# A change to a kernel

A Trainium2 kernel in Tile. Each change is traced through the code before it is run; then its result is given, and at the end why.

## The inputs

From the reference program:

~~~python
D_MODEL = 2048
BATCH = 1
SEQ = 256
DEPTH = 2
D_CONV = D_MODEL // 2
CONV_WIDTH = 31
D_POOL = D_MODEL // 2
POOL_WINDOWS = (2, 4, 8, 16)
POOL_GROUP = D_POOL // len(POOL_WINDOWS)
D_SHORT = D_MODEL
SHORT_WIDTH = 3
D_FF = -(-8 * D_MODEL // (3 * 256)) * 256
N_EVEN = (DEPTH + 1) // 2
N_ODD = DEPTH // 2
EPS = 1e-6
kernel_name = 'hybrid_conformer_pool_shortconv_block'
_drawn_inputs = setup_inputs
def setup_inputs(seed: int = 0) -> dict:
    key = jax.random.key(seed)
    ks = jax.random.split(key, 20)
    d = D_MODEL
    x = jax.random.normal(ks[0], (BATCH, SEQ, d), jnp.float32)
    mix_norm_e = 1.0 + 0.02 * jax.random.normal(ks[1], (N_EVEN, d), jnp.float32)
    w_in_e = _normal(ks[2], (N_EVEN, d, 2 * D_CONV + D_POOL), d)
    conv_w_e = _normal(ks[3], (N_EVEN, CONV_WIDTH, D_CONV), CONV_WIDTH)
    conv_b_e = 0.02 * jax.random.normal(ks[4], (N_EVEN, D_CONV), jnp.float32)
    ln_g_e = 1.0 + 0.02 * jax.random.normal(ks[5], (N_EVEN, D_CONV), jnp.float32)
    ln_b_e = 0.02 * jax.random.normal(ks[6], (N_EVEN, D_CONV), jnp.float32)
    w_pool_e = _normal(ks[7], (N_EVEN, len(POOL_WINDOWS), POOL_GROUP, POOL_GROUP), POOL_GROUP)
    pool_scale_e = 1.0 + 0.02 * jax.random.normal(ks[8], (N_EVEN, D_POOL), jnp.float32)
    w_out_e = _normal(ks[9], (N_EVEN, D_CONV + D_POOL, d), D_CONV + D_POOL)
    mix_norm_o = 1.0 + 0.02 * jax.random.normal(ks[10], (N_ODD, d), jnp.float32)
    w_in_o = _normal(ks[11], (N_ODD, d, 3 * D_SHORT), d)
    conv_w_o = _normal(ks[12], (N_ODD, SHORT_WIDTH, D_SHORT), SHORT_WIDTH)
    w_out_o = _normal(ks[13], (N_ODD, D_SHORT, d), D_SHORT)
    ffn_norm = 1.0 + 0.02 * jax.random.normal(ks[14], (DEPTH, d), jnp.float32)
    w_gate = _normal(ks[15], (DEPTH, d, D_FF), d)
    w_up = _normal(ks[16], (DEPTH, d, D_FF), d)
    w_down = _normal(ks[17], (DEPTH, D_FF, d), D_FF)
    final_norm = 1.0 + 0.02 * jax.random.normal(ks[18], (d,), jnp.float32)
    return {'x': x, 'mix_norm_e': mix_norm_e, 'w_in_e': w_in_e, 'conv_w_e': conv_w_e,
            'conv_b_e': conv_b_e, 'ln_g_e': ln_g_e, 'ln_b_e': ln_b_e, 'w_pool_e': w_pool_e,
            'pool_scale_e': pool_scale_e, 'w_out_e': w_out_e, 'mix_norm_o': mix_norm_o,
            'w_in_o': w_in_o, 'conv_w_o': conv_w_o, 'w_out_o': w_out_o, 'ffn_norm': ffn_norm,
            'w_gate': w_gate, 'w_up': w_up, 'w_down': w_down, 'final_norm': final_norm}
def setup_inputs(seed=0):
    import zlib
    import numpy as np
    out = dict(_drawn_inputs(seed))
    spreads = {}
    factors = {'mix_norm_e': 2.921,
     'ln_g_e': 19.951,
     'ln_b_e': 21.259,
     'pool_scale_e': 4.055,
     'mix_norm_o': 2.696,
     'ffn_norm': 2.831,
     'final_norm': 8.082,
     'conv_b_e': 4.981}
    for name, (base, spread) in spreads.items():
        noise = np.random.default_rng([zlib.crc32(name.encode()), seed]).standard_normal(out[name].shape)
        drawn = base * np.exp(spread * noise) if base else spread * noise
        out[name] = __import__('jax').numpy.asarray(drawn.astype(out[name].dtype))
    for name, factor in factors.items():
        out[name] = (out[name] * factor).astype(out[name].dtype)
    return out
~~~

## The kernel

This version passes the check below.

~~~python
from collections import deque
from contextlib import ExitStack, nullcontext
from functools import partial
import numpy as np
import concourse.bass as bass
import concourse.tile as tile
from concourse import mybir
from concourse._compat import with_exitstack
F32 = mybir.dt.float32
F32R = mybir.dt.float32r
AF = mybir.ActivationFunctionType
ALU = mybir.AluOpType
PSUM = bass.MemoryType.PSUM
P = 128
T = 256
D = 2048
NC = D // P
DC = 1024
NA = DC // P
FF = 5632
NF = FF // P
NH = NF // 2
CW = 31
SW = 3
EPS = 1e-6
WINDOWS = (2, 4, 8, 16)
M0_ORDER = (
    ("pool", 3), ("conv", 2), ("conv", 3), ("pool", 2), ("conv", 4), ("conv", 5), ("pool", 1),
    ("pool", 0), ("conv", 6), ("conv", 7),
)
POOL_ORDER = [i for kind, i in M0_ORDER if kind == "pool"]
POOL_CHUNKS = [2 * g + j for g in POOL_ORDER for j in range(2)]
VECS = {}
_at = 0
for _name, _n in (
    ("mix_norm_e", NC), ("mix_norm_o", NC), ("ffn_norm0", NC), ("ffn_norm1", NC),
    ("final_norm", NC), ("conv_b", NA), ("ln_g", NA), ("ln_b", NA), ("pool_scale", NA),
    ("conv_w_e", NA * CW), ("conv_w_o", NC * SW), ("identity", P),
):
    VECS[_name] = _at
    _at += _n
NVEC = _at
SECTIONS = ((1, 7), (2, 2), (2, 4), (2, 3), (2, 3), (2, 3))
SIZES = [2 * g + p for g, p in SECTIONS]
FIRST = [sum(SIZES[:i]) for i in range(len(SIZES))]
SLOT_A = max(SIZES[0::2])
SLOTS = SLOT_A + max(SIZES[1::2])
LEAD = (96,) + (0,) * len(SECTIONS)
FORMS_AT, REST_AT = 28, 70
TAIL = (0,) * (len(SECTIONS) - 1) + (30, 0)
FORMS = ("M1", "M2", "M3", "M7", "M5", "M6", "M4")
SUB_OF = {"M1": (0, 0), "M3": (1, 0), "M2": (1, 512), "M5": (2, 0), "M7": (2, 512), "M6": (3, 0), "M4": (3, 512)}
SUB_FIRST = (0, 2, 6, 10)
STEPS = 14
RUN = 14
GROUP_STEPS = 4 * STEPS
def section_order(i):
    g, p = SECTIONS[i]
    return list(range(2 * g, 2 * g + p)) + list(range(2 * g))
def window_counts(w):
    blocks = 0
    if w < len(SECTIONS):
        blocks += SECTIONS[w][1] * 2 * NC
    if w:
        blocks += SIZES[w - 1] * NC
    steps = SECTIONS[w][0] * GROUP_STEPS if w < len(SECTIONS) else 0
    return blocks, steps
def merged(w):
    blocks, steps = window_counts(w)
    inner = blocks - LEAD[w] - TAIL[w]
    kinds = [0] * LEAD[w]
    done = 0
    for b in range(inner + 1):
        upto = steps if b == inner else steps * b // inner // RUN * RUN
        kinds += [1] * (upto - done)
        done = upto
        if b < inner:
            kinds.append(0)
    return kinds + [0] * TAIL[w]
WINDOW_KINDS = [merged(w) for w in range(len(SECTIONS) + 1)]
M0_BLOCKS = 24 * NC + 16 + NC * NC
M1_BLOCKS = 48 * NC + NC * NC
KINDS = [0] * M0_BLOCKS
for _w in WINDOW_KINDS:
    KINDS += _w
KINDS += [0] * M1_BLOCKS
for _w in WINDOW_KINDS:
    KINDS += _w
P_AT = [t for t, kind in enumerate(KINDS) if not kind]
S_AT = [t for t, kind in enumerate(KINDS) if kind]
N_P = len(P_AT)
X_CHUNKS = [1] + [2] * 7 + [1]
def x_of(u):
    return X_CHUNKS[u] if u < len(X_CHUNKS) else 0
def p_units():
    sizes = [4 * n for n in X_CHUNKS]
    while sum(sizes) < N_P:
        sizes.append(min(16, N_P - sum(sizes)))
    at = 0
    for n in sizes:
        yield P_AT[at], "P", at, n
        at += n
PIECE = 8
UNITS = sorted([*p_units(), *((S_AT[i], "S", i // STEPS, 16) for i in range(0, len(S_AT), STEPS))])
UNITS = [(t, kind, at, n + 2 * x_of(u)) for u, (t, kind, at, n) in enumerate(UNITS)]
UNIT_AT = [sum(u[3] for u in UNITS[:i]) for i in range(len(UNITS))]
N_BLOCKS = sum(u[3] for u in UNITS)
def all_pieces():
    for u, (t, kind, at, n) in enumerate(UNITS):
        if kind == "P":
            x = 2 * x_of(u)
            for o in range(0, n - x, PIECE):
                yield P_AT[at + o], u, ("P", at + o), (x + o, min(PIECE, n - x - o))
        else:
            for sub, first in enumerate(SUB_FIRST):
                yield S_AT[at * STEPS + first], u, ("S", at, sub), sub
PIECES = sorted(all_pieces(), key=lambda x: x[0])
REST_AT0 = 3
LOOK = 3
LOOK_M0 = 4
AHEAD = 2
WARM = 12
KEEP = 8
XS_AT = 112
Y_AT = 16
CAT_AT = 80
SF_AT = 68
S_SHIFT = 12
W_ROOM = PIECE * P + 64
SPARE_AT = 56
SPARE = range(0, M0_BLOCKS - 64)
POOL_SPLIT = range(72, 24 * NC + 16 + 7 * NC + 8)
PRODUCTS = range(2, CW, 2)
PACE = {"dve": 3.2, "ln": 3.0, "wait": 1.0, "now": 0.0, "form": 6.0}
@with_exitstack
def block_kernel(ctx: ExitStack, tc: tile.TileContext, xT: bass.AP, xtok: bass.AP, vec: bass.AP, wall: bass.AP, out: bass.AP):
    nc = tc.nc
    const = ctx.enter_context(tc.tile_pool(name="const", bufs=1))
    act = ctx.enter_context(tc.tile_pool(name="act", bufs=1))
    wst = ctx.enter_context(tc.tile_pool(name="wst", bufs=4))
    whl = ctx.enter_context(tc.tile_pool(name="whl", bufs=5))
    tmp = ctx.enter_context(tc.tile_pool(name="tmp", bufs=2))
    ps_st = ctx.enter_context(tc.tile_pool(name="ps_st", bufs=1, space=PSUM))
    banks = {}
    loaded, ready = {}, {}
    cursor = {"token": 0, "piece": 0, "P": 0, "S": 0}
    relief = []
    def new_acc(shape=(P, T), name="acc"):
        return banks["acc"].tile(list(shape), F32, name=name, tag="acc")
    def fetch(u):
        if u < len(UNITS) and u not in loaded:
            n, off = UNITS[u][3], UNIT_AT[u] * P * P
            loaded[u] = w = wst.tile([P, 16 * P], F32, name="w")
            state_pe["dma"] = nc.sync.dma_start(w[:, : n * P], wall[off : off + n * P * P].rearrange("(p f) -> p f", p=P)).ins
    def halves_of(src, at, n, engine, spare=False):
        if spare:
            hi, lo = (banks["spare"].tile([P, W_ROOM], F32R, name=x)[:, SPARE_AT : SPARE_AT + n] for x in ("hi", "lo"))
        else:
            hi, lo = (whl.tile([P, W_ROOM], F32R, name=x)[:, at : at + n] for x in ("hi", "lo"))
        nc.scalar.copy(hi, src)
        engine.tensor_tensor(out=lo, in0=src, in1=hi, op=ALU.subtract)
        return hi, lo
    def prepare(i):
        if i >= len(PIECES):
            return
        _, u, key, what = PIECES[i]
        if key in ready:
            return
        fetch(u)
        w = loaded[u]
        if key[0] == "P":
            o, n = what
            for j in range(x_of(u)):
                norm.scale(sum(X_CHUNKS[:u]) + j, w[:, j * T : (j + 1) * T])
            engine = nc.vector
            if key[1] in POOL_SPLIT:
                if relief:
                    relief.pop()
                else:
                    engine = nc.gpsimd
            ready[key] = halves_of(w[:, o * P : (o + n) * P], 0, n * P, engine, key[1] in SPARE and i % 6 == 5)
            return
        lo, n = ((0, 512), (1024, 1024), (0, 1024), (1024, 1024))[what]
        ready[key] = halves_of(w[:, lo : lo + n], S_SHIFT, n, nc.vector)
        if what == 0:
            nc.vector.tensor_tensor(out=w[:, :1024], in0=w[:, 512:1536], in1=w[:, :1024], op=ALU.subtract)
        if what == 1:
            nc.vector.tensor_tensor(out=w[:, 1024:1536], in0=w[:, 1024:1536], in1=w[:, :512], op=ALU.subtract)
            nc.vector.tensor_tensor(out=w[:, 1536:], in0=w[:, 1024:1536], in1=w[:, 1536:], op=ALU.subtract)
    def advance():
        t, i = cursor["token"], cursor["piece"]
        while i < len(PIECES) and PIECES[i][0] <= t:
            i += 1
        look = LOOK_M0 if t < M0_BLOCKS else LOOK
        for j in range(cursor["piece"], i + look):
            prepare(j)
        if i + look <= len(PIECES):
            for u in range(PIECES[i + look - 1][1] + 1, PIECES[i + look - 1][1] + AHEAD):
                fetch(u)
        cursor["token"], cursor["piece"] = t + 1, i
    def next_block():
        assert KINDS[cursor["token"]] == 0
        advance()
        b = cursor["P"]
        cursor["P"] = b + 1
        at = max(k[1] for k in ready if k[0] == "P" and k[1] <= b)
        hi, lo = ready[("P", at)]
        for k in [k for k in ready if k[0] == "P" and k[1] < at]:
            ready.pop(k)
        o = (b - at) * P
        return hi[:, o : o + P], lo[:, o : o + P]
    def next_step():
        assert KINDS[cursor["token"]] == 1
        advance()
        i = cursor["S"]
        cursor["S"] = i + 1
        unit, step = divmod(i, STEPS)
        form, j = FORMS[step // 2], step % 2
        sub, at = SUB_OF[form]
        if step == 0:
            for k in [k for k in ready if k[0] == "S" and k[1] < unit]:
                ready.pop(k)
        hi, lo = (x[:, at + 256 * j : at + 256 * j + 256] for x in ready["S", unit, sub])
        return unit % 4, form, j, hi, lo
    queues = {name: deque() for name in ("dve", "ln", "wait")}
    credit = dict.fromkeys(queues, 0.0)
    def later(name, cost, *steps):
        queues[name].extend((cost, step) for step in steps)
    def tick():
        for name, q in queues.items():
            credit[name] = credit[name] + 1.0 if q else 0.0
            while q and credit[name] >= PACE[q[0][0]]:
                cost, step = q.popleft()
                credit[name] -= PACE[cost]
                step()
    def drain():
        while any(queues.values()):
            for q in queues.values():
                if q:
                    q.popleft()[1]()
    def product(acc, hi, lo, x, first, last):
        nc.tensor.matmul(acc, hi, x[:, :T], start=first, stop=False)
        nc.tensor.matmul(acc, hi, x[:, T:], start=False, stop=False)
        state_pe["last"] = nc.tensor.matmul(acc, lo, x[:, :T], start=False, stop=last).ins
    def matmul_chunks(xs, ks, n=1, behind=None, accs=None):
        accs = accs or [new_acc() for _ in range(n)]
        for i, k in enumerate(ks):
            first, last = i == 0, i == len(ks) - 1
            for acc in accs:
                hi, lo = next_block()
                product(acc, hi, lo, xs[:, k, :], first, last)
                tick()
            if behind is not None:
                behind(k)
        return accs
    phase = [None]
    state_pe = {}
    def split(dst, src, scale=None):
        if scale is None:
            nc.scalar.copy(dst[:, :T], src)
            nc.vector.tensor_tensor(out=dst[:, T:], in0=src, in1=dst[:, :T], op=ALU.subtract)
        else:
            nc.scalar.activation(dst[:, :T], src, AF.Copy, scale=scale)
            nc.vector.scalar_tensor_tensor(out=dst[:, T:], in0=src, scalar=scale, in1=dst[:, :T], op0=ALU.mult, op1=ALU.subtract)
    v = const.tile([P, NVEC], F32, name="v")
    def col(name, i):
        return v[:, VECS[name] + i : VECS[name] + i + 1]
    identity = v[:, VECS["identity"] :]
    h = act.tile([P, NC, T], F32, name="h")
    xs_room = act.tile([P, NC * 2 * T + 64], F32R, name="xs")
    def moving(room, at, n):
        return room[:, at // 4 : at // 4 + n * 2 * T].rearrange("p (c t) -> p c t", c=n)
    ones = const.tile([P, P], F32, name="ones")
    nc.gpsimd.memset(ones, 1.0)
    idle = ps_st.tile([P, P], F32, name="idle", tag="st")
    for _ in range(WARM):
        nc.tensor.matmul(idle, ones, ones, start=True, stop=True)
    eps = const.tile([P, 1], F32, name="eps")
    nc.gpsimd.memset(eps, EPS)
    warm = const.tile([P, 1], F32, name="warm")
    nc.scalar.activation(warm, ones[:, :1], AF.Sqrt)
    corr = const.tile([P, 4, 2, 16], F32, name="corr")
    nc.gpsimd.memset(corr, 1.0)
    for g, w in enumerate(WINDOWS):
        for t in range(w - 1):
            nc.gpsimd.memset(corr[:, g, :, t : t + 1], w / (t + 1))
    def rsqrt_of(*totals, scale, halves=False, st=None, keep=None):
        small = ps_st.tile([P, 8], F32, name="st", tag="st")
        if st is None:
            st = small[:, :2]
        for i, x in enumerate(totals):
            for j in range(2):
                mm = nc.tensor.matmul(st[:, j : j + 1], x[:, j * P : (j + 1) * P], ones[:, :1], start=i == j == 0, stop=i == len(totals) - 1, skip_group_check=True)
        if halves:
            idle = new_acc((P, P), "idle")
            with tc.issue_after(mm.ins):
                for _ in range(KEEP):
                    nc.tensor.matmul(idle, ones, ones, start=True, stop=True)
        return spread_over(small, st, scale, halves, keep)
    def spread_over(small, st, scale, halves=False, keep=None):
        var, root, e = (small[:, 2 * i : 2 * i + 2] for i in range(1, 4))
        y, yy = (tmp.tile([P, 2], F32, name=n, bufs=1) for n in ("inv", "inv2"))
        state_pe["root"] = nc.scalar.activation(root, st, AF.Sqrt, scale=scale, bias=eps).ins
        nc.vector.tensor_scalar(out=var, in0=st, scalar1=scale, scalar2=EPS, op0=ALU.mult, op1=ALU.add)
        nc.vector.reciprocal(y, root)
        nc.vector.tensor_tensor(out=yy, in0=y, in1=y, op=ALU.mult)
        nc.vector.tensor_tensor(out=e, in0=var, in1=yy, op=ALU.mult)
        nc.vector.tensor_scalar(out=e, in0=e, scalar1=-0.5, scalar2=1.5, op0=ALU.mult, op1=ALU.add)
        nc.vector.tensor_tensor(out=e, in0=e, in1=y, op=ALU.mult)
        if keep is not None:
            nc.vector.tensor_copy(out=keep, in_=e)
        diag = tmp.tile([P, T], F32, name="diag", tag="sq")
        spread = [new_acc((P, P), "half") for _ in range(2)] if halves else None
        for j in range(2):
            nc.vector.tensor_tensor(out=diag[:, j * P : (j + 1) * P], in0=identity, in1=e[:, j : j + 1].broadcast_to([P, P]), op=ALU.mult)
            if halves:
                nc.tensor.matmul(spread[j], ones, diag[:, j * P : (j + 1) * P], start=True, stop=True)
        if halves:
            return spread
        return partial(over_features, diag)
    def over_features(x):
        st = ps_st.tile([P, T], F32, name="st", tag="st")
        nc.tensor.matmul(st, ones, x, start=True, stop=True)
        return st
    class Norm:
        def __init__(self, gain, at=0, final=False):
            self.gain, self.final = gain, final
            self.xs = moving(xs_room, at, NC)
            self.sums = []
        def add(self, c):
            self.scale(c)
            self.square(c)
            if self.final:
                nc.scalar.activation(h[:, c, :], h[:, c, :], AF.Copy, scale=col(self.gain, c))
                if c == NC - 2:
                    nc.scalar.activation(warm, self.sums[0][:, :1], AF.Sqrt)
        def scale(self, c, src=None):
            if not self.final:
                split(self.xs[:, c, :], h[:, c, :] if src is None else src, col(self.gain, c))
        def square(self, c):
            if c == 0:
                self.sums.append(tmp.tile([P, T], F32, name="sumsq", bufs=1))
                nc.scalar.activation(self.sums[0], h[:, c, :], AF.Square)
                return
            sq = tmp.tile([P, T], F32, name="sq")
            nc.scalar.activation(sq, h[:, c, :], AF.Square)
            if c < NC - 1:
                nc.gpsimd.tensor_tensor(out=self.sums[0], in0=self.sums[0], in1=sq, op=ALU.add)
            else:
                self.sums.append(sq)
        def rstd(self, sums=None, keep=None, behind=False):
            spread = rsqrt_of(*self.sums, scale=1.0 / D, st=sums, keep=keep)
            def rest():
                with tc.issue_after(state_pe["last"]) if behind else nullcontext():
                    st = spread()
                r = tmp.tile([P, T], F32, name="rstd", bufs=1)
                nc.vector.tensor_copy(out=r, in_=st)
                return r
            return rest if behind else rest()
    def project(src, ks, norm=None):
        for n in range(NC):
            (acc,) = matmul_chunks(src, ks)
            nc.vector.tensor_tensor(out=h[:, n, :], in0=acc, in1=h[:, n, :], op=ALU.add)
            if norm is not None:
                norm.add(n)
    def scaled(acc, r, name):
        pool, tag, bufs = phase[0]
        s = pool.tile([P, T], F32, name=name, tag=tag or name, bufs=bufs)
        nc.vector.tensor_tensor(out=s, in0=acc, in1=r, op=ALU.mult)
        return s
    norm = Norm("mix_norm_e", XS_AT)
    xs = norm.xs
    nc.sync.dma_start(v[:, :NC], vec[:, :NC])
    def behind_weights(dst, src):
        with tc.issue_after(state_pe["dma"]):
            nc.sync.dma_start(dst, src)
    def loads_behind(k):
        if k == 1:
            behind_weights(v[:, NC:], vec[:, NC:])
        if k in (0, 4):
            j = k // 4
            rows = x0_pool.tile([P, D], F32, name="rows")
            behind_weights(rows, xtok[:, j, :])
            nc.scalar.activation(rows, rows, AF.Square, accum_out=rowsq[:, j : j + 1])
    x0 = ctx.enter_context(ExitStack())
    x0_pool = x0.enter_context(tc.tile_pool(name="x0", bufs=1))
    rowsq = const.tile([P, 2], F32, name="rowsq")
    every = range(NC)
    with tc.tile_pool(name="ps0", bufs=5, space=PSUM) as ps0, tc.tile_pool(name="m0", bufs=1) as m0, tc.tile_pool(name="ps_side", bufs=2, space=PSUM) as ps_side:
        phase[0] = m0, None, 2
        banks["acc"] = ps0
        banks["spare"] = m0
        pad = CW - 1
        a_in = m0.tile([P, NA, pad + T], F32, name="a_in")
        nc.gpsimd.memset(a_in[:, :, :pad], 0.0)
        conv = m0.tile([P, NA, T], F32, name="conv")
        cat = moving(m0.tile([P, NA * 2 * T + 128], F32R, name="cat"), CAT_AT, NA)
        total = m0.tile([P, 2, T], F32, name="total")
        sides, prods, state = {}, {}, {}
        def pair(x):
            return x.unsqueeze(1).broadcast_to([P, 2, T])
        def tap(c, k):
            if k == 0:
                sides[c] = ps_side.tile([P, 2, T], F32, name="side")
            if k + 1 in PRODUCTS:
                prods[c, k + 1] = m0.tile([P, 2, T], F32, name="prod", bufs=3)
            side = sides[c]
            for j in range(2):
                if k + 1 in PRODUCTS:
                    nc.scalar.activation(prods[c, k + 1][:, j, :], a_in[:, c + j, k + 1 : k + 1 + T], AF.Copy, scale=col("conv_w_e", (c + j) * CW + k + 1))
                src, wt, dst = a_in[:, c + j, k : k + T], col("conv_w_e", (c + j) * CW + k), side[:, j, :]
                if k == 0:
                    nc.vector.tensor_scalar(out=dst, in0=src, scalar1=wt, scalar2=col("conv_b", c + j), op0=ALU.mult, op1=ALU.add)
                elif k not in PRODUCTS:
                    nc.vector.scalar_tensor_tensor(out=dst, in0=src, scalar=wt, in1=dst, op0=ALU.mult, op1=ALU.add)
            if k in PRODUCTS:
                nc.vector.tensor_tensor(out=side, in0=side, in1=prods.pop((c, k)), op=ALU.add)
        def convolved(c):
            side = sides.pop(c)
            if c == NA - 2:
                nc.vector.tensor_tensor(out=conv[:, c:, :], in0=side, in1=pair(state["mean"]), op=ALU.subtract)
                later("ln", "now", ln_shift)
                later("ln", "ln", ln_squares, ln_rstd, *(partial(ln_out, c) for c in range(0, NA, 2)))
                return
            nc.scalar.copy(conv[:, c : c + 2, :], side)
            if c:
                nc.vector.tensor_tensor(out=total, in0=side, in1=total if c > 2 else conv[:, :2, :], op=ALU.add)
            if c == NA - 4:
                later("ln", "ln", ln_mean, *(partial(ln_center, c) for c in range(0, NA - 2, 2)))
        def convolve(c):
            later("dve", "dve", *(partial(tap, c, k) for k in range(CW)))
            later("dve", "now", partial(convolved, c))
        def ln_mean():
            state["st"] = st = ps_st.tile([P, 2 * T], F32, name="st", tag="st")
            for j in range(2):
                nc.tensor.matmul(st[:, :T], ones, total[:, j, :], start=j == 0, stop=j == 1)
            state["mean"] = mean = m0.tile([P, T], F32, name="mean", bufs=1)
            nc.scalar.activation(mean, st[:, :T], AF.Copy, scale=1.0 / (DC - 2 * P))
            nc.scalar.activation(st[:, T:], st[:, :T], AF.Copy, scale=1.0 / (DC - 2 * P))
        def ln_center(c):
            cc = conv[:, c : c + 2, :]
            nc.vector.tensor_tensor(out=cc, in0=cc, in1=pair(state["st"][:, T:]), op=ALU.subtract)
            if c == 0:
                nc.scalar.activation(total, cc, AF.Square)
            else:
                sq = m0.tile([P, 2, T], F32, name="pm", bufs=2)
                nc.scalar.activation(sq, cc, AF.Square)
                nc.gpsimd.tensor_tensor(out=total, in0=total, in1=sq, op=ALU.add)
            if c == NA - 4:
                nc.gpsimd.tensor_tensor(out=total[:, 0, :], in0=total[:, 0, :], in1=total[:, 1, :], op=ALU.add)
        def per_token(dst, x, first, last):
            for j in range(2):
                nc.tensor.matmul(dst[:, j : j + 1], x[:, j * P : (j + 1) * P], ones[:, :1], start=first and j == 0, stop=last, skip_group_check=True)
        def ln_shift():
            rest = m0.tile([P, T], F32, name="rest", bufs=1)
            nc.vector.tensor_tensor(out=rest, in0=conv[:, NA - 2, :], in1=conv[:, NA - 1, :], op=ALU.add)
            state["st"] = st = ps_st.tile([P, 2 * T], F32, name="st", tag="st")
            nc.scalar.activation(rest, rest, AF.Copy, scale=1.0 / DC)
            nc.tensor.matmul(st[:, T:], ones, rest, start=True, stop=True)
            per_token(st[:, 8:10], rest, True, True)
        def ln_squares():
            sq = m0.tile([P, 2, T], F32, name="pm", bufs=2)
            nc.scalar.activation(sq, conv[:, NA - 2 :, :], AF.Square)
            nc.vector.tensor_tensor(out=sq[:, 0, :], in0=sq[:, 0, :], in1=sq[:, 1, :], op=ALU.add)
            st = state["st"]
            per_token(st[:, :2], total[:, 0, :], True, False)
            per_token(st[:, :2], sq[:, 0, :], False, True)
            shift = tmp.tile([P, 2], F32, name="var", bufs=1)
            nc.vector.tensor_copy(out=shift, in_=st[:, 8:10])
            nc.vector.tensor_tensor(out=shift, in0=st[:, 8:10], in1=shift, op=ALU.mult)
            nc.vector.scalar_tensor_tensor(out=st[:, :2], in0=st[:, :2], scalar=1.0 / DC, in1=shift, op0=ALU.mult, op1=ALU.subtract)
            for c in range(0, NA, 2):
                cc = conv[:, c : c + 2, :]
                nc.vector.tensor_tensor(out=cc, in0=cc, in1=pair(st[:, T:]), op=ALU.subtract)
        def ln_rstd():
            st = state["st"]
            state["rstd"] = spread_over(st, st[:, :2], 1.0)()
        def ln_out(c):
            cc = conv[:, c : c + 2, :]
            nc.vector.tensor_tensor(out=cc, in0=cc, in1=pair(state["rstd"]), op=ALU.mult)
            for j in range(2):
                nc.scalar.activation(conv[:, c + j, :], conv[:, c + j, :], AF.Silu, scale=col("ln_g", c + j), bias=col("ln_b", c + j))
            dst = cat[:, c : c + 2, :]
            nc.scalar.copy(dst[:, :, :T], cc)
            nc.vector.tensor_tensor(out=dst[:, :, T:], in0=cc, in1=dst[:, :, :T], op=ALU.subtract)
        def gated(acc_v, acc_g, c):
            gate = scaled(acc_g, r, "gate")
            nc.scalar.activation(gate, gate, AF.Sigmoid)
            val = acc_v
            nc.vector.tensor_tensor(out=val, in0=val, in1=r, op=ALU.mult)
            nc.vector.tensor_tensor(out=a_in[:, c, pad:], in0=val, in1=gate, op=ALU.mult)
            if c % 2:
                convolve(c - 1)
        first = matmul_chunks(xs, every, n=4, behind=loads_behind)
        rest = norm.rstd(rowsq, behind=True)
        for at in (0, NC // 2):
            behind_weights(h[:, at : at + NC // 2, :], xT[:, at : at + NC // 2, :])
        with tc.issue_after(state_pe["root"]):
            nc.scalar.activation(warm, rowsq[:, :1], AF.Sigmoid)
        def rest_behind(k):
            nonlocal r
            if k == REST_AT0:
                r = rest()
                for c in range(2):
                    gated(first[2 * c], first[2 * c + 1], c)
        r = None
        early = matmul_chunks(xs, every, behind=rest_behind)
        early += matmul_chunks(xs, every, accs=[ps_side.tile([P, 2, T], F32, name="side")[:, 0, :]])
        pp = 15
        def pooled(g, accs=None):
            w = WINDOWS[g]
            xp = m0.tile([P, 2, pp + T], F32, name="xp", bufs=2)
            nc.gpsimd.memset(xp[:, :, :pp], 0.0)
            less = m0.tile([P, 2, T], F32, name="pm", bufs=2)
            for j in range(2):
                acc = accs[j] if accs else matmul_chunks(xs, every)[0]
                nc.vector.tensor_tensor(out=xp[:, j, pp:], in0=acc, in1=r, op=ALU.mult)
                nc.scalar.activation(less[:, j, :], xp[:, j, pp:], AF.Copy, scale=-float(w))
            cur, step = xp, 1
            while step < w:
                nxt = m0.tile([P, 2, pp + T], F32, name="sw", bufs=2)
                lo = pp - (w - 2 * step)
                nc.gpsimd.tensor_tensor(out=nxt[:, :, lo:], in0=cur[:, :, lo:], in1=cur[:, :, lo - step : pp + T - step], op=ALU.add)
                cur, step = nxt, 2 * step
            nc.gpsimd.tensor_tensor(out=cur[:, :, pp : pp + w - 1], in0=cur[:, :, pp : pp + w - 1], in1=corr[:, g, :, : w - 1], op=ALU.mult)
            nc.gpsimd.tensor_tensor(out=less, in0=cur[:, :, pp:], in1=less, op=ALU.add)
            dst = cat[:, 2 * g : 2 * g + 2, :]
            nc.scalar.activation(dst[:, :, :T], less, AF.Copy, scale=1.0 / w)
            nc.vector.scalar_tensor_tensor(out=dst[:, :, T:], in0=less, scalar=1.0 / w, in1=dst[:, :, :T], op0=ALU.mult, op1=ALU.subtract)
            relief.append(1)
        for kind, i in M0_ORDER:
            if kind == "pool":
                pooled(i, early)
                early = None
                continue
            (acc_v,) = matmul_chunks(xs, every)
            (acc_g,) = matmul_chunks(xs, every)
            gated(acc_v, acc_g, i)
        for g in POOL_ORDER:
            for j in range(2):
                (acc,) = matmul_chunks(cat, range(2 * g, 2 * g + 2))
                split(xs[:, 2 * g + j, :], acc, col("pool_scale", 2 * g + j))
        project(xs, POOL_CHUNKS)
        drain()
        norm = Norm("ffn_norm0", XS_AT)
        project(cat, range(NA), norm)
    def s_forms(room, norm, scratch, k):
        f = scratch[:, k % 4 * 4 * P : (k % 4 + 1) * 4 * P].rearrange("p (q t) -> p q t", q=4)
        for i in range(2):
            nc.scalar.activation(f[:, 2 * i : 2 * i + 2, :], h[:, 2 * k + i, :].rearrange("p (j t) -> p j t", j=2), AF.Copy, scale=col(norm.gain, 2 * k + i))
        a11, a21, a12, a22 = (f[:, q, :] for q in range(4))
        nc.vector.tensor_tensor(out=a22, in0=a21, in1=a22, op=ALU.add)
        nc.vector.tensor_tensor(out=a21, in0=a11, in1=a21, op=ALU.subtract)
        nc.vector.tensor_tensor(out=a11, in0=a22, in1=a11, op=ALU.subtract)
        nc.vector.tensor_tensor(out=a12, in0=a12, in1=a11, op=ALU.subtract)
        nc.scalar.copy(room[:, k, 0], f)
        nc.vector.tensor_tensor(out=room[:, k, 1], in0=f, in1=room[:, k, 0], op=ALU.subtract)
    def swiglu(norm, following, at):
        with tc.tile_pool(name="ffn", bufs=1) as fp:
            phase[0] = fp, "ev", 8
            y = moving(fp.tile([P, SLOTS * 2 * T + 128], F32R, name="y"), at, SLOTS)
            sf = fp.tile([P, 8 * 2 * 4 * P + 128], F32R, name="sf")[:, SF_AT : SF_AT + 8 * 2 * 4 * P]
            sf = sf.rearrange("p (k l q t) -> p k l q t", k=8, l=2, q=4)
            rtok = fp.tile([P, 2], F32, name="rtok")
            state = {}
            first_block = cursor["P"]
            def rstd():
                state["rest"] = norm.rstd(keep=rtok, behind=True)
            def token_sums():
                scratch = wst.tile([P, 16 * P], F32, name="w")
                for k in range(8):
                    later("wait", "form", partial(s_forms, sf, norm, scratch, k))
            def ev(name):
                return fp.tile([P, T], F32, name=name, tag="ev", bufs=8)
            def stationary(form, k):
                if form in ("M1", "M2", "M4"):
                    c, t = {"M1": (0, 0), "M2": (1, 0), "M4": (1, P)}[form]
                    x = norm.xs[:, 2 * k + c, :]
                    return x[:, t : t + P], x[:, T + t : T + t + P]
                q = {"M6": 0, "M7": 1, "M3": 2, "M5": 3}[form]
                return sf[:, k, 0, q, :], sf[:, k, 1, q, :]
            def turned(slot, ya, yb):
                bank = new_acc((P, 2, T))
                for t, part in enumerate((ya, yb)):
                    for c in range(2):
                        nc.tensor.transpose(bank[:, c, t * P : (t + 1) * P], part[:, c * P : (c + 1) * P], identity)
                dst = y[:, slot : slot + 2, :]
                nc.scalar.copy(dst[:, :, :T], bank)
                nc.vector.tensor_tensor(out=dst[:, :, T:], in0=bank, in1=dst[:, :, :T], op=ALU.subtract)
            def combine(form, slot):
                A, B, C, E = state["banks"]
                add = nc.vector.tensor_tensor
                if form == "M2":
                    state["a"], state["c11"] = ev("a"), ev("c11")
                    nc.scalar.copy(state["a"], A[:, :T])
                    add(out=state["c11"], in0=A[:, T:], in1=state["a"], op=ALU.add)
                elif form == "M6":
                    state["v"] = ev("v")
                    a, v_ = state["a"], state["v"]
                    add(out=a, in0=C[:, T:], in1=a, op=ALU.add)
                    add(out=v_, in0=B[:, :T], in1=a, op=ALU.add)
                    add(out=a, in0=B[:, T:], in1=a, op=ALU.add)
                    add(out=v_, in0=C[:, :T], in1=v_, op=ALU.add)
                elif form == "M4":
                    a, c11, v_, c21 = state["a"], state["c11"], state["v"], ev("c21")
                    add(out=c21, in0=a, in1=E, op=ALU.subtract)
                    add(out=a, in0=C[:, :T], in1=a, op=ALU.add)
                    for j, (gate, up) in enumerate(((c11, v_), (c21, a))):
                        r1 = rtok[:, j : j + 1]
                        nc.scalar.activation(gate, gate, AF.Silu, scale=r1)
                        nc.vector.scalar_tensor_tensor(out=up, in0=up, scalar=r1, in1=gate, op0=ALU.mult, op1=ALU.mult)
                    pending.append((cursor["token"] + 20, partial(turned, slot, v_, a)))
            place = {"M1": (0, 0), "M2": (0, T), "M3": (1, 0), "M7": (1, T), "M5": (2, 0), "M6": (2, T), "M4": (3, 0)}
            def s_stream(w):
                base = SLOT_A * (w % 2)
                for g in range(SECTIONS[w][0]):
                    for i in range(GROUP_STEPS):
                        yield
                        unit, form, j, hi, lo = next_step()
                        if i == 0:
                            state["banks"] = [banks["s"].tile([P, 2 * T if q < 3 else T], F32, name=f"s{q}") for q in range(4)]
                        b, o = place[form]
                        acc = state["banks"][b][:, o : o + T]
                        xh, xl = stationary(form, 2 * unit + j)
                        first = unit == 0 and j == 0 and o == 0
                        last = unit == 3 and j == 1
                        nc.tensor.matmul(acc, xh, hi, start=first, stop=False, skip_group_check=True)
                        nc.tensor.matmul(acc, xl, hi, start=False, stop=False, skip_group_check=True)
                        nc.tensor.matmul(acc, xh, lo, start=False, stop=last, skip_group_check=True)
                        if last:
                            combine(form, base + 2 * g)
            def p_stream(w):
                if w < len(SECTIONS):
                    g, p = SECTIONS[w]
                    base = SLOT_A * (w % 2)
                    jobs, held = 0, []
                    def gate_of(pair, acc):
                        gate = scaled(acc, state["r"], "gate")
                        nc.scalar.activation(gate, gate, AF.Silu)
                        pair.append(gate)
                    def up_of(pair, c, acc):
                        up = scaled(acc, state["r"], "val")
                        nc.vector.tensor_tensor(out=up, in0=up, in1=pair[0], op=ALU.mult)
                        split(y[:, base + c, :], up)
                    for c in range(2 * g, 2 * g + p):
                        pair = []
                        for half in range(2):
                            if w == 0 and jobs in (3, 4):
                                acc = banks["s"].tile([P, 2 * T], F32, name=f"s{jobs - 3}")[:, :T]
                            else:
                                acc = new_acc()
                            for k in every:
                                yield
                                product(acc, *next_block(), norm.xs[:, k, :], k == 0, k == NC - 1)
                                at = cursor["P"] - first_block
                                if w == 0 and at == FORMS_AT:
                                    token_sums()
                                if w == 0 and at == REST_AT:
                                    state["r"] = state["rest"]()
                                    while held:
                                        held.pop(0)()
                            jobs += 1
                            if w == 0 and jobs == 1:
                                rstd()
                            evict = partial(up_of, pair, c, acc) if half else partial(gate_of, pair, acc)
                            if "r" in state:
                                evict()
                            else:
                                held.append(evict)
                if w:
                    base, order = SLOT_A * ((w - 1) % 2), section_order(w - 1)
                    for n in range(NC):
                        acc = new_acc()
                        for i, c in enumerate(order):
                            yield
                            product(acc, *next_block(), y[:, base + c, :], i == 0, i == len(order) - 1)
                        nc.vector.tensor_tensor(out=h[:, n, :], in0=acc, in1=h[:, n, :], op=ALU.add)
                        if w == len(SECTIONS) and following is not None:
                            following.add(n)
            for w, kinds in enumerate(WINDOW_KINDS):
                streams = [p_stream(w), s_stream(w) if w < len(SECTIONS) else iter(())]
                for stream in streams:
                    next(stream, None)
                for kind in kinds:
                    next(streams[kind], None)
                    tick()
                    while pending and pending[0][0] <= cursor["token"]:
                        pending.pop(0)[1]()
                assert all(next(stream, "end") == "end" for stream in streams)
            assert not pending
    pending = []
    x0.close()
    banks["acc"] = ctx.enter_context(tc.tile_pool(name="ps", bufs=3, space=PSUM))
    banks["s"] = ctx.enter_context(tc.tile_pool(name="ps_s", bufs=1, space=PSUM))
    after = Norm("mix_norm_o", XS_AT)
    swiglu(norm, after, Y_AT)
    norm = Norm("ffn_norm1", XS_AT)
    with tc.tile_pool(name="m1", bufs=1) as m1:
        phase[0] = m1, None, 2
        z = moving(m1.tile([P, NC * 2 * T + 128], F32R, name="z"), Y_AT, NC)
        pad = SW - 1
        r = None
        for c in range(NC):
            (acc_c,) = matmul_chunks(after.xs, every)
            if r is None:
                r = after.rstd()
            cg = scaled(acc_c, r, "gate")
            (acc_v,) = matmul_chunks(after.xs, every)
            vv = scaled(acc_v, r, "val")
            cv = m1.tile([P, pad + T], F32, name="cv", bufs=2)
            nc.gpsimd.memset(cv[:, :pad], 0.0)
            nc.vector.tensor_tensor(out=cv[:, pad:], in0=cg, in1=vv, op=ALU.mult)
            wc = VECS["conv_w_o"] + c * SW
            co = m1.tile([P, T], F32, name="co", bufs=2)
            nc.vector.tensor_scalar(out=co, in0=cv[:, :T], scalar1=v[:, wc : wc + 1], scalar2=None, op0=ALU.mult)
            for k in range(1, SW):
                nc.vector.scalar_tensor_tensor(out=co, in0=cv[:, k : k + T], scalar=v[:, wc + k : wc + k + 1], in1=co, op0=ALU.mult, op1=ALU.add)
            (acc_b,) = matmul_chunks(after.xs, every)
            bg = scaled(acc_b, r, "pv")
            nc.vector.tensor_tensor(out=bg, in0=bg, in1=co, op=ALU.mult)
            split(z[:, c, :], bg)
        project(z, every, norm)
    last = Norm("final_norm", final=True)
    swiglu(norm, last, Y_AT)
    halves = rsqrt_of(*last.sums, scale=1.0 / D, halves=True)
    with tc.tile_pool(name="fin", bufs=1) as fin:
        res = fin.tile([P, 2, NC, P], F32, name="res")
        start = None
        for j, pieces in enumerate((((0, 2), (2, 6), (8, 8)), ((0, 8), (8, 6), (14, 2)))):
            for at, n in pieces:
                with tc.issue_after(start) if start is not None else nullcontext():
                    part = h[:, at : at + n, j * P : (j + 1) * P]
                    by = halves[j].unsqueeze(1).broadcast_to([P, n, P])
                    start = nc.vector.tensor_tensor(out=res[:, j, at : at + n, :], in0=part, in1=by, op=ALU.mult).ins
                nc.sync.dma_start(out[:, j, at : at + n, :], res[:, j, at : at + n, :])
def _blocks(w):
    k, n = w.shape
    return w.reshape(k // P, P, n // P, P).transpose(2, 0, 1, 3)
def _cols(a):
    return a.reshape(-1, P).T
def _layout(i):
    parts, fours = [], []
    def put(b):
        parts.append(b.reshape(-1, P, P))
    e = _blocks(i["w_in_e"][0])
    put(np.stack([e[0], e[NA], e[1], e[NA + 1]], axis=1))
    for kind, c in M0_ORDER:
        if kind == "pool":
            put(e[2 * NA + 2 * c : 2 * NA + 2 * c + 2])
        else:
            put(e[c])
            put(e[NA + c])
    for g in POOL_ORDER:
        put(_blocks(i["w_pool_e"][0, g]))
    o = _blocks(i["w_out_e"][0])
    put(o[:, [NA + c for c in POOL_CHUNKS]])
    put(o[:, :NA])
    def ffn(layer):
        g, u, d = (_blocks(i[n][layer]) for n in ("w_gate", "w_up", "w_down"))
        wide = [i[n][layer].reshape(4, 2, 2, P, FF) for n in ("w_gate", "w_up")]
        for w in range(len(SECTIONS) + 1):
            if w < len(SECTIONS):
                groups, p = SECTIONS[w]
                s = slice(FIRST[w] + 2 * groups, FIRST[w] + 2 * groups + p)
                put(np.stack([g[s], u[s]], axis=1))
                for q in range(groups):
                    s = slice((FIRST[w] + 2 * q) * P, (FIRST[w] + 2 * q + 2) * P)
                    gate, up = (x[..., s] for x in wide)
                    four = np.stack([gate[:, :, 0], up[:, :, 0], up[:, :, 1], gate[:, :, 1]], axis=1)
                    fours.append(four.transpose(0, 3, 1, 2, 4).reshape(4, P, 16 * P))
            if w:
                put(d[:, [FIRST[w - 1] + c for c in section_order(w - 1)]])
    ffn(0)
    m = _blocks(i["w_in_o"][0]).reshape(3, NC, NC, P, P)
    put(np.stack([m[1], m[2], m[0]], axis=1))
    put(_blocks(i["w_out_o"][0]))
    ffn(1)
    wall = np.empty(N_BLOCKS * P * P, np.float32)
    blocks = np.concatenate(parts)
    fours = np.concatenate(fours)
    xT = i["x"][0].T.reshape(NC, P, T).transpose(1, 0, 2)
    for u, ((_, kind, first, n), at) in enumerate(zip(UNITS, UNIT_AT)):
        unit = wall[at * P * P : (at + n) * P * P].reshape(P, n * P)
        if kind == "P":
            chunks, done = x_of(u), sum(X_CHUNKS[:u])
            unit[:, : chunks * T].reshape(P, chunks, T)[:] = xT[:, done : done + chunks]
            unit.reshape(P, n, P)[:, 2 * chunks :] = blocks[first : first + n - 2 * chunks].transpose(1, 0, 2)
        else:
            unit[:] = fours[first]
    vec = np.concatenate(
        [
            _cols(i["mix_norm_e"][0]), _cols(i["mix_norm_o"][0]), _cols(i["ffn_norm"][0]), _cols(i["ffn_norm"][1]),
            _cols(i["final_norm"]), _cols(i["conv_b_e"][0]), _cols(i["ln_g_e"][0]), _cols(i["ln_b_e"][0]),
            _cols(i["pool_scale_e"][0]),
            i["conv_w_e"][0].reshape(CW, NA, P).transpose(2, 1, 0).reshape(P, -1),
            i["conv_w_o"][0].reshape(SW, NC, P).transpose(2, 1, 0).reshape(P, -1),
            np.eye(P, dtype=np.float32),
        ],
        axis=1,
    )
    xtok = i["x"][0].reshape(2, P, D).transpose(1, 0, 2)
    return {"xT": np.ascontiguousarray(xT), "xtok": np.ascontiguousarray(xtok), "vec": np.ascontiguousarray(vec), "wall": wall}
def kernel(**inputs):
    import concourse.bacc as _bacc
    from concourse.bass_utils import run_bass_kernel_spmd as _run
    arrays = _layout({k: np.asarray(a) for k, a in inputs.items()})
    nc = _bacc.Bacc("TRN2", target_bir_lowering=False, num_devices=1)
    args = [nc.dram_tensor(f"in_{n}", a.shape, F32, kind="ExternalInput").ap() for n, a in arrays.items()]
    args.append(nc.dram_tensor("out_0", (P, 2, NC, P), F32, kind="ExternalOutput").ap())
    with tile.TileContext(nc, schedule_with_timeline_sim=True) as tc:
        block_kernel(tc, *args)
    r = _run(nc, [{f"in_{n}": a for n, a in arrays.items()}], core_ids=[0])
    got = np.asarray(r.results[0]["out_0"])
    return np.ascontiguousarray(got.transpose(1, 3, 2, 0)).reshape(1, T, D)
~~~

## The check

Each version is built for the chip and then run in the instruction-level simulator with its race detector on. The run must end, and the outputs must be finite and agree with the reference within bounds. A version can fail by a data race, a semaphore race, a deadlock, NaN or inf, wrong values, a read of memory that it has not written, or a refusal by the build. The simulator fills memory that was never written with NaN and refuses most reads of bytes that still belong to an earlier tile. Tile gives a tile its slot at its first write; tiles of one tag take their slots in the order in which the code first writes them, while other ready work may be reordered; a deadlock over slots is found when the kernel is built.

## Change 1, to the kernel above

~~~diff
--- before.py
+++ after.py
@@ -377,11 +377,12 @@
     def loads_behind(k):
         if k == 1:
             behind_weights(v[:, NC:], vec[:, NC:])
-        if k in (0, 4):
-            j = k // 4
-            rows = x0_pool.tile([P, D], F32, name="rows")
-            behind_weights(rows, xtok[:, j, :])
-            nc.scalar.activation(rows, rows, AF.Square, accum_out=rowsq[:, j : j + 1])
+        if k == 4:
+            square_rows(1)
+    def square_rows(j):
+        rows = x0_pool.tile([P, D], F32, name="rows")
+        behind_weights(rows, xtok[:, j, :])
+        nc.scalar.activation(rows, rows, AF.Square, accum_out=rowsq[:, j : j + 1])
     x0 = ctx.enter_context(ExitStack())
     x0_pool = x0.enter_context(tc.tile_pool(name="x0", bufs=1))
     rowsq = const.tile([P, 2], F32, name="rowsq")
~~~

### Trace

1. The diff has one hunk, in `loads_behind` and just after it. The branch `if k in (0, 4)` with `j = k // 4` becomes `if k == 4: square_rows(1)`. The three body lines move into a new function `square_rows(j)`: the tile `rows` in pool `x0` (bufs=1), a DMA from `xtok[:, j, :]`, and a Square activation with `accum_out=rowsq[:, j : j + 1]`. The touched buffers are `rows` [P, D] and `rowsq` [P, 2] in `const`. No PSUM bank or weight unit changes.

2. Which calls run now? `first = matmul_chunks(xs, every, n=4, behind=loads_behind)` calls `behind(k)` for k = 0..15. At k=0 nothing matches. At k=1 `behind_weights(v[:, NC:], vec[:, NC:])` runs. At k=4 `square_rows(1)` runs: `rows` is allocated, `xtok[:, 1, :]` is loaded, and the accumulator goes to `rowsq[:, 1:2]`. From k=5 to k=15 nothing happens.

3. Is there a call `square_rows(0)` anywhere? The diff adds a definition and one call with argument 1. The post-change file is the printed kernel plus this hunk, and the hunk is the only one. A search of the printed kernel for `square_rows` finds nothing, since the name is new. So `square_rows(0)` is never called.

4. Does another line write `rowsq[:, 0:1]`? The uses of `rowsq` are: `rowsq = const.tile([P, 2], F32, name="rowsq")`, the accumulator output, `norm.rstd(rowsq, behind=True)`, and `nc.scalar.activation(warm, rowsq[:, :1], AF.Sigmoid)`. No memset touches it. In `const` with bufs=1, each name is its own tag, so no earlier tile shares its slot. Column 0 therefore has no writer.

5. Who reads column 0? `norm.rstd(rowsq, behind=True)` passes `st=sums` into `rsqrt_of(*self.sums, scale=1.0 / D, st=sums, keep=keep)`. For this first norm `self.sums` is empty, because only `scale` is called from `prepare`, so the loop over `totals` issues no matmul and does not fill `st`. Then `spread_over(small, st, scale, halves, keep)` runs `nc.scalar.activation(root, st, AF.Sqrt, scale=scale, bias=eps)` with `st` = `rowsq`, both columns. Column 0 is read here without a write.

6. Does the tile's slot matter? Tile gives the slot at the first write, which is the accumulator output to column 1. The slot then exists, so the build has no reason to refuse on account of an unplaced tile. The 4 bytes per partition of column 0 remain as the simulator filled them, with NaN.

7. Which form does the failure take? If the NaN flowed on, `root[:, 0]`, `var[:, 0]`, `y[:, 0]` and `e[:, 0]` would be NaN. `diag[:, 0:P]` is `identity` times `e[:, 0]`, and the ones matmul spreads NaN to tokens 0..127, so `r` would be NaN in half of its columns. The NaN would reach `h`, and the output would not be finite. The cause is a read of never-written memory, and its visible sign is NaN in that read.

8. Does anything stop the run earlier? The name `square_rows` is bound after `loads_behind` is defined but before `matmul_chunks` calls it, and `x0_pool` and `rowsq` are also bound by then, so no name error arises. `rows` with bufs=1 now has one tile instead of two, so there is less slot pressure and no wait cycle. The order of the weights' DMAs is unchanged, as `state_pe["dma"]` is set by `fetch` before k=4. The `x0.close()` call is untouched.

9. Is column 1 still right? `accum_out` sums the squares of token rows 128..255 over D=2048, and its reader depends on that write through the same tile. The dependency on column 1 stands. Nothing races, since column 0 has no writer to be unordered with.

10. Weighing: one fault is certain on every schedule, the read of `rowsq[:, :1]` by the Sqrt in `spread_over` (and by the Sigmoid warm-up, which is issued after it). Between letters, the bytes are uninitialised rather than computed to NaN, and the first event is the read itself. The check's "read of memory that it has not written" names this most directly; the NaN in the outputs is the alternative reading of the same fault. The forecast is a failure by an unwritten read at the first norm's root.

Verdict before the run: it reads memory that it has not written, or goes out of bounds (chance of passing: 2 in 100).

### Result

The version read memory that it had not written, or went out of bounds.

~~~text
RuntimeError: Attempt to read data for sbuf tensor rowsq_127 (id: 13) accessed memory that's partially uninitialized
~~~

## Why change 1 failed

Another version passed the same check. Against the failing version:

~~~diff
--- before.py
+++ after.py
@@ -386,6 +386,9 @@
     x0 = ctx.enter_context(ExitStack())
     x0_pool = x0.enter_context(tc.tile_pool(name="x0", bufs=1))
     rowsq = const.tile([P, 2], F32, name="rowsq")
+    for u in range(5):
+        fetch(u)
+    square_rows(0)
     every = range(NC)
     with tc.tile_pool(name="ps0", bufs=5, space=PSUM) as ps0, tc.tile_pool(name="m0", bufs=1) as m0, tc.tile_pool(name="ps_side", bufs=2, space=PSUM) as ps_side:
         phase[0] = m0, None, 2
~~~

`loads_behind` used to square both token halves under `if k in (0, 4)`, with `j = k // 4` giving 0 and 1. The failing version keeps only `if k == 4: square_rows(1)`, and nothing calls `square_rows(0)`. The tile `rowsq`, [P, 2], is therefore written only in `rowsq[:, 1:2]`. `norm.rstd(rowsq, behind=True)` passes the whole tile as `st`. `self.sums` is empty for this norm, so `rsqrt_of` issues no matmul into it, and `spread_over` reads both columns in the Sqrt activation and again in `tensor_scalar`. Column 0 has no writer, hence "partially uninitialized" on `rowsq_127`. The message does not name the reading instruction. The Sigmoid on `rowsq[:, :1]` is issued after the Sqrt, so it is not the first reader; the Sqrt and the `tensor_scalar` are on different engines, and the message does not tell which of them was stopped.

The added `square_rows(0)` writes column 0 and is a cure: it computes the missing sums of tokens 0 to 127. The `fetch` loop before it sets `state_pe["dma"]`, which `behind_weights` reads.

The deciding rule is the checker's: a read such as the Sqrt's or the `tensor_scalar`'s must find written bytes. A chip would be harmed too: by the code, leftover SBUF bytes would stand for the sums of tokens 0 to 127 and give a wrong `r` there (not run).

The trace in hindsight. The cause named is the real one. Step 3 decided it: the new function has one call, with argument 1, and step 4 showed that no other line writes column 0. Step 5 rightly followed the empty `self.sums` to the Sqrt over both columns. The message settles the doubt left in steps 7 and 10: the run stops at the read of `rowsq`, before NaN spreads to an output. It does not show the half-wide NaN of step 7, which is not run. Step 5 leaves out the second reader, `nc.vector.tensor_scalar(out=var, in0=st, ...)`, which changes nothing in the finding. No step rested on left-out lines.

To carry over. When a loop's body is moved into a function and its condition is narrowed, list the argument of every call and match it against each column that later code reads; here index 0 lost its only writer while the whole tile was still read.
